# A change to a kernel

A Trainium2 kernel in Tile. Each change is traced through the code before it is run; then its result is given, and at the end why.

## The inputs

From the reference program:

~~~python
D_MODEL = 1024
BATCH = 1
SEQ = 256
DEPTH = 2
HEAD_DIM = 64
A_HEADS = 8
A_KV = 2
B_HEADS = 8
B_KV = 2
C_HEADS = 4
C_KV = 2
C_V_DIM = 2 * HEAD_DIM
WINDOW = 128
BLOCK = 128
GRID_W = 64
ROPE_THETA = 10000.0
NUM_BUCKETS = 32
MAX_DISTANCE = 128
N_BIAS_HEADS = B_HEADS + C_HEADS
D_FF = 2816
N_BRANCH = 3
BRANCH_WIDTH = 512
EPS = 1e-6
A_Q_W = A_HEADS * HEAD_DIM
A_KV_W = A_KV * HEAD_DIM
B_Q_W = B_HEADS * HEAD_DIM
B_KV_W = B_KV * HEAD_DIM
C_Q_W = C_HEADS * 2 * HEAD_DIM
C_K_W = C_KV * 2 * HEAD_DIM
C_V_W = C_KV * C_V_DIM
IN_SIZES = (A_Q_W, A_KV_W, A_KV_W, B_Q_W, B_KV_W, B_KV_W, C_Q_W, C_K_W, C_V_W, N_BRANCH * D_MODEL)
IN_COLS = sum(IN_SIZES)
CTX_LEN = 256
N_MIXERS = 2
N_FNET_LAYERS = (DEPTH + 1) // 2
N_RWKV_LAYERS = DEPTH // 2
N_VRES_LAYERS = N_RWKV_LAYERS - 1
FNET_GROUPS = 4
FNET_GROUP_DIM = D_MODEL // FNET_GROUPS
HEAD_SIZE = 64
N_HEADS = D_MODEL // HEAD_SIZE
D_DECAY_LORA = 64
D_AAA_LORA = 64
D_MV_LORA = 32
D_GATE_LORA = 128
N_DIRS = 2
def setup_inputs(seed=0):
    out = dict(first_inputs(seed))
    for name, value in second_inputs(seed + 1).items():
        if name != "x":
            out[name + "_2"] = value
    return out
def setup_inputs(seed=0):
    import zlib
    import numpy as np
    out = dict(_drawn_inputs(seed))
    spreads = {}
    factors = {'norm_ffn1': 3.62,
     'qnorm_a': 8.0,
     'knorm_a': 8.0,
     'sink_b': 33.778,
     'subln_c': 12.517,
     'norm_ffn2': 4.301,
     'ada_b_2': 4.118,
     'fnet_bo_2': 8.0,
     'rw_w1_2': 4.464,
     'rw_w2_2': 3.807,
     'rw_lnx_w_2': 3.604,
     'rw_lnx_b_2': 39.504}
    for name, (base, spread) in spreads.items():
        noise = np.random.default_rng([zlib.crc32(name.encode()), seed]).standard_normal(out[name].shape)
        drawn = base * np.exp(spread * noise) if base else spread * noise
        out[name] = __import__('jax').numpy.asarray(drawn.astype(out[name].dtype))
    for name, factor in factors.items():
        out[name] = (out[name] * factor).astype(out[name].dtype)
    return out
~~~

## The kernel

This version passes the check below. Parts that the changes do not touch are left out, as marked.

~~~python
import math
from contextlib import ExitStack
import concourse.bass as bass
import concourse.tile as tile
from concourse import mybir
F32 = mybir.dt.float32
F32R = mybir.dt.float32r
BF16 = mybir.dt.bfloat16
U32 = mybir.dt.uint32
AF = mybir.ActivationFunctionType
OP = mybir.AluOpType
AX = mybir.AxisListType
PSUM = bass.MemoryType.PSUM
DRAM = bass.MemoryType.DRAM
T = 256
D = 1024
# ... lines 17 to 26 stand in the diff
    c = {}
    c["ident"] = np.eye(128, dtype=f32)
    c["flip"] = np.ascontiguousarray(np.eye(128, dtype=f32)[::-1])
    rows = np.repeat(np.arange(T // 64), 64).astype(f32)
    cols = np.tile(np.arange(64), T // 64).astype(f32)
    freqs = (f32(10000.0) ** (-np.arange(0, 32, 2, dtype=f32) / f32(32))).astype(f32)
    tabs = []
    for fn, sign in ((np.cos, 1.0), (np.sin, -1.0)):
        r, k = fn(rows[:, None] * freqs), fn(cols[:, None] * freqs)
        tabs.append(np.concatenate([sign * r, r, sign * k, k], axis=1))
# ... lines 37 to 40 left out
    bucket = bucket + np.where(rel > 0, 16, 0)
    c["bucket"] = (bucket[None, :] == np.arange(32)[:, None]).astype(f32)
    wm = np.zeros((12, 512), f32)
    wm[:8, n > 128] = NEG
    c["wmask"] = wm
    ang = 2.0 * np.pi * ((np.arange(T)[:, None] * np.arange(T)[None, :]) % T) / T
    c["dft"] = (np.concatenate([np.cos(ang[:, :129]), -np.sin(ang[:, 1:128]), np.cos(ang), np.sin(ang)], 1) / 16.0).astype(f32)
    r = np.arange(16)
    c["blk"] = np.repeat(np.eye(16, dtype=f32)[:, :, None], 32, 2)
    c["blk4"] = np.repeat((r[:, None] % 4 == np.arange(4)[None, :]).astype(f32)[:, :, None], 32, 2)
# ... lines 51 to 68 stand in the diff
    c["iota"] = np.tile(np.arange(T, dtype=f32), (128, 1))
    c["tok"] = (np.arange(128)[:, None] + 128 * np.arange(2)[None, :]).astype(f32)
    return c
class Net:
    def __init__(self, nc, tc, ins, out, scratch):
        self.nc, self.tc, self.i, self.out, self.scratch = nc, tc, ins, out, scratch
    def load(self, src, shape):
        ring = self.ring
        if isinstance(ring, list):
            (a, na), (b, nb) = ring
# ... lines 79 to 97 left out
    def mm(self, out, lhsT, rhs, start=True, stop=True):
        self.nc.tensor.matmul(out, lhsT, rhs, start=start, stop=stop)
    def tr(self, out, in_):
        n = in_.shape[0]
        self.nc.tensor.transpose(out, in_, self.ident[:n, :n])
    def rsqrt(self, out, in_, scale, eps):
        nc = self.nc
        nc.vector.tensor_scalar(out, in_, scale, eps, op0=OP.mult, op1=OP.add)
# ... lines 106 to 117 left out
    def feature_vec(self, src, name, n=8):
# ... lines 119 to 142 left out
    def halves_T(self, tiles, n, scale=None):
# ... lines 144 to 147 left out
            p = self.ps.tile([128, n, 128], F32, name="tr", bufs=PB["tr"])
# ... lines 149 to 156 left out
            pt = [self.ps.tile([128, 512], F32, name="mm", bufs=PB["mm"]) for _ in range(2)]
# ... lines 158 to 169 left out
    def ffn(self, x, g, win, wout):
# ... lines 171 to 175 left out
        for f in range(11):
            pt = [self.ps.tile([128, 2, 256], F32, name="mm", bufs=PB["mm"]) for _ in range(2)]
            for kh in range(2):
                raw = self.ring.tile([128, 4, 2, 256], F32, name="raw")
                for q in range(2):
                    c0 = q * FF + f * 256
# ... lines 182 to 210 left out
    def bias_table(self):
# ... lines 212 to 214 left out
        oh, wm, rows, flip = raw[:32, :512], raw[:12, 512:1024], raw[:12, 1024:1536], raw[:, 1536:1664]
# ... lines 216 to 220 left out
        p = self.ps.tile([12, 512], F32, name="mm", bufs=PB["mm"])
# ... lines 222 to 232 left out
                p = self.ps.tile([128, 512], F32, name="mm", bufs=PB["mm"])
# ... lines 234 to 242 left out
        nm = self.small.tile([128, 2], F32, name="nm")
        src = p
# ... lines 245 to 265 left out
    def copy(self, o, p):
        self._flip ^= 1
        if self._flip:
            self.nc.scalar.copy(o, p)
        else:
            self.nc.vector.tensor_copy(o, p)
# ... lines 272 to 276 left out
        rh = []
# ... lines 278 to 321 left out
        qs = []
# ... lines 323 to 326 left out
                tb = self.small.tile([128, 2, 64], F32, name="rt" + nm)
# ... lines 328 to 371 left out
            py = self.ps.tile([128, 8, 64], F32, name="py", bufs=PB["py"])
# ... lines 373 to 398 left out
        qs = []
# ... lines 400 to 423 left out
        qs = []
# ... lines 425 to 432 left out
            py = self.ps.tile([128, 4, 128], F32, name="py", bufs=PB["py"])
# ... lines 434 to 454 left out
            r = self.small.tile([128, 4], F32, name="rc")
# ... lines 456 to 474 left out
            self.bias = b1.tile([128, 12, 384], F32, name="bias")
# ... lines 476 to 493 left out
    def final_norm(self, x, g, dst=None):
# ... lines 495 to 518 left out
                p = self.ps.tile([128, 512], F32, name="mm", bufs=PB["mm"])
# ... lines 520 to 542 left out
    def ada_row(self, l, m, r, pool, bufs=2):
        o = pool.tile([128, D], F32, name="gB", bufs=bufs)
        src = self.scratch["ada"][l, r, m * D:(m + 1) * D]
# ... lines 546 to 561 left out
            p = self.ps.tile([128, 2, T], F32, name="fq", bufs=NB["fq"])
# ... lines 563 to 571 left out
            p = self.ps.tile([128, 2, T], F32, name="fq", bufs=NB["fq"])
# ... lines 573 to 576 left out
            z = fa.tile([128, 2, T], F32, name="fz", bufs=NB["fz"])
# ... lines 578 to 595 left out
        for nm, shape in (("blk", [16, 512]), ("blk4", [16, 128]), ("grpsel", [16, 4]), ("tok", [128, 2]), ("iota", [128, T])):
# ... lines 597 to 609 left out
        rt = pool.tile([128, 8, 16], F32, name="rt" + name)
# ... lines 611 to 613 left out
        p = self.ps.tile([128, 16], F32, name="tr", bufs=PB["tr"])
        for k in range(8):
            self.mm(p, sb[:, k], rt[:, k], k == 0, k == 7)
        c = pool.tile([128, 16], F32, name="rc" + name)
# ... lines 618 to 620 left out
    def route(self, l, r, x, tp, tb, router, xs, gt):
        nc = self.nc
        s, a = self.mods[l, 1, r]
        rt, rc = router
        xT = [tp.tile([128, 4, T], F32, name="b4", bufs=2) for _ in range(2)]
        for k2 in range(4):
            p = self.ps.tile([128, 2, T], F32, name="rt", bufs=NB["rt"])
# ... lines 628 to 633 left out
        p = self.ps.tile([128, 2, 16], F32, name="tr", bufs=PB["tr"])
# ... lines 635 to 638 left out
        nm = self.small.tile([128, 2], F32, name="rnm")
# ... lines 640 to 642 left out
        nc.vector.tensor_reduce(nm, av, axis=AX.X, op=OP.max)
        nc.vector.tensor_sub(av, av, bc(nm))
        nc.scalar.activation(av, av, AF.Exp)
        nc.vector.tensor_reduce(nm, av, axis=AX.X, op=OP.add)
# ... lines 647 to 649 left out
        p = self.ps.tile([16, T], F32, name="tr", bufs=PB["tr"])
# ... lines 651 to 664 left out
        ohp = self.ps.tile([128, 512], F32, name="rt", bufs=NB["rt"])
# ... lines 666 to 677 left out
        oh = [tp.tile([128, 512], F32R, name="oh", bufs=2) for _ in range(2)]
        for e in range(0, 16, 8):
            es = slice(e * 32, (e + 8) * 32)
            for t in range(2):
                nc.vector.tensor_scalar(oh[t][:, es], ohp[:, es], tb["tok"][:, t:t + 1], None, op0=OP.is_equal)
            for k2 in range(4):
                p = self.ps.tile([128, 2, T], F32, name="rt", bufs=NB["rt"])
                for kk in range(2):
# ... lines 686 to 690 left out
                    pv = p[:, kk].rearrange("p (e s) -> p e s", s=32)
# ... lines 692 to 696 left out
        p = self.ps.tile([128, 2, 4], F32, name="tr", bufs=PB["tr"])
        for n, src in enumerate((idf, vals)):
# ... lines 699 to 702 left out
    def first_layer(self, parts):
        nc, i, far = self.nc, self.i, self.far
        xs2 = (self.x, self.ctx)
        with ExitStack() as es, ExitStack() as right:
            pool = lambda name, bufs, e=es, **k: e.enter_context(self.tc.tile_pool(name=name, bufs=bufs, reuse_waits="tile", **k))
            ra = pool("ring", NB["ra"])
# ... lines 709 to 712 left out
            if "m0" in parts:
                xs = mp.tile([128, 8, 16, 64], F32, name="xs")
                gt = [mp.tile([128, 2, 4], F32, name=f"gt{r}") for r in range(2)]
                tb = self.route_tables(mp)
            with ExitStack() as e2:
                tp = pool("tp", 1, e2)
                if "f" in parts:
                    with ExitStack() as er:
# ... lines 721 to 726 left out
                        with ExitStack() as ea:
# ... lines 728 to 743 left out
                            if "m0" in parts:
                                rt = [self.router(mp, 0, r, str(r), mp) for r in range(2)]
# ... lines 746 to 748 left out
                elif "m0" in parts:
                    rt = [self.router(mp, 0, r, str(r), mp) for r in range(2)]
# ... lines 751 to 756 left out
    def experts(self, l, streams, xs, gt, iota, mp):
        nc, i = self.nc, self.i
        ns = len(streams)
        M = 32 * ns
# ... lines 761 to 763 left out
        wg, wu, wd = (i[n][l] for n in ("moe_wg_2", "moe_wu_2", "moe_wd_2"))
        gB = [self.ada_row(l, 5, r, mp) for r in range(ns)]
        for e in range(16):
            ps = []
            for m in (wg, wu):
                p = self.ps.tile([128, 512], F32, name="mm", bufs=PB["mm"])[:, :w]
# ... lines 770 to 779 left out
            p = self.ps.tile([128, 4, 128], F32, name="tr", bufs=PB["tr"])
# ... lines 781 to 784 left out
            py = self.ps.tile([128, 512], F32, name="mm", bufs=PB["mm"])[:, :w]
# ... lines 786 to 796 left out
            for c in range(ct):
                for r in range(ns):
                    p0 = c * M + r * 32
                    cs = slice(c * w, (c + 1) * w)
# ... lines 801 to 803 left out
            for r, x in enumerate(streams):
# ... lines 805 to 807 left out
                for t in range(2):
                    for hh in range(2):
                        cs = slice(hh * 512, (hh + 1) * 512)
                        p = self.ps.tile([128, 512], F32, name="rt", bufs=NB["rt"])
                        self.mm(p, ot[:, t * 128:(t + 1) * 128], stg[r][:, cs])
                        nc.vector.tensor_add(x[t][:, cs], x[t][:, cs], p)
    def bank(self, pool, srcs, name, tag="tr"):
        nc = self.nc
        rows = pool.tile([128, 128], F32, name="brows", bufs=1)
        out, n0 = [], 0
        for src in srcs:
# ... lines 819 to 827 left out
    def cp(self, eng, out, in_):
        if eng == 0:
            self.nc.gpsimd.tensor_scalar(out, in_, 1.0, None, op0=OP.mult)
        elif eng == 1:
            self.nc.vector.tensor_copy(out, in_)
        else:
            self.nc.scalar.copy(out, in_)
    def pmul(self, out, a, b):
        self.nc.gpsimd.tensor_mul(out, a, b)
    def rwkv(self, es, experts):
        nc, i = self.nc, self.i
        pool = lambda name, bufs, **k: es.enter_context(self.tc.tile_pool(name=name, bufs=bufs, reuse_waits="tile", **k))
# ... lines 840 to 846 stand in the diff
        w["mix"], w["a0"], w["kk"], w["ka"], w["rk"] = self.bank(rp, [
            flat(i["rw_mix_2"][0]), flat(i["rw_a0_2"][0]), i["rw_kk_2"][0], i["rw_ka_2"][0], flat(i["rw_rk_2"][0])], "rbank")
        w["a0h"] = rp.tile([128, 16], F32, name="a0h")
        nc.vector.tensor_scalar(w["a0h"], w["a0"], 0.5, None, op0=OP.mult)
        w["ka2"] = rp.tile([128, 8], F32, name="ka2")
        nc.vector.tensor_scalar(w["ka2"], w["ka"], -1.0, 2.0, op0=OP.mult, op1=OP.add)
        w["rkh"] = rp.tile([128, 8, 2], F32, name="rkh")
        for q in range(2):
            nc.vector.tensor_scalar(w["rkh"][:, :, q], w["rk"], 0.5, w["halfsel"][:, q:q + 1], op0=OP.mult, op1=OP.mult)
        w["nln2"] = rp.tile([128, 1], F32, name="nln2")
# ... lines 857 to 859 left out
        with ExitStack() as es1:
            jp = es1.enter_context(self.tc.tile_pool(name="jp", bufs=1, reuse_waits="tile"))
            self.hl = es1.enter_context(self.tc.tile_pool(name="hl", bufs=NB["rh"], reuse_waits="tile"))
            self.ring = es1.enter_context(self.tc.tile_pool(name="ring", bufs=NB["rr"], reuse_waits="tile"))
            for nm, shape in (("hsum", [128, 32]), ("hback", [128, 4, 128])):
                w[nm] = jp.tile(shape, F32, name=nm)
# ... lines 866 to 869 left out
        self.far.close()
        self.psx.close()
        yp = pool("yp", 1)
        y = yp.tile([128, 2, D], F32, name="y")
# ... lines 874 to 893 stand in the diff
            turn = 0
            for hpp in range(4):
                f0 = hpp * 256
                g = {}
                q = nc.sync if hpp else nc.gpsimd
                for nm, src in (("w2", i["rw_w2_2"]), ("a2", i["rw_a2_2"])):
                    g[nm] = w[nm][hpp % NW]
                    for d in range(2):
                        q.dma_start(g[nm][d * 64:(d + 1) * 64, d], src[0, d, :, f0:f0 + 256])
                g["w0"] = gp.tile([128, 2, 256], F32, name="w0", bufs=2)
                src = i["rw_w0_2"][0]
                q.dma_start(g["w0"], bass.AP(tensor=src.tensor, offset=src.offset + f0, ap=[[0, 128], [D, 2], [1, 256]]))
# ... lines 906 to 913 stand in the diff
                    for r in (1, 0):
                        st = self.rwkv_group(gp, hpp, d, r, g, y, st, turn)
                        turn += 2
                self.rwkv_norm(gp, hpp, g, y)
# ... lines 918 to 920 left out
        for t in range(2):
            nc.sync.dma_start(self.x[t], self.scratch["x"][t * 128:(t + 1) * 128])
# ... lines 923 to 930 left out
    def rwkv_project(self, rp, jp, xs):
# ... lines 932 to 934 left out
        for r, x in enumerate(xs):
# ... lines 936 to 947 left out
            def diff(c0, c1, step, line):
                n = abs(step)
                for c in range(c0, c1):
# ... lines 951 to 953 left out
                    far = slice(0, line - n) if step < 0 else slice(n, line)
# ... lines 955 to 966 left out
            o = jp.tile([128, 2 * T], F32, name="mk", bufs=3)[:, :ns * T]
# ... lines 968 to 973 left out
                hi = jp.tile([128, 2 * T], F32R, name="mh", bufs=NB["mh"])[:, :ns * T]
# ... lines 975 to 987 left out
            p = self.ps.tile([128, 512], F32, name="mm", bufs=PB["mm"])[:, :ns * T]
# ... lines 989 to 1017 left out
        def put_k(n, ps):
            ts = []
            sums = self.ps.tile([128, 512], F32, name="mm", bufs=PB["mm"])
            for b, p in enumerate(ps):
                hp = 4 * n + b
                t = jp.tile([128, 2, 2, T], F32, name="pk", bufs=NB["pk"])
                pv = p.rearrange("p (r t) -> p r t", t=T)
# ... lines 1025 to 1036 left out
                q = self.ps.tile([128, 2, T], F32, name="mm", bufs=PB["mm"])
# ... lines 1038 to 1041 left out
        def project_v():
            m = halves(3, 2)
            for n in range(2):
                ps = [self.ps.tile([128, 512], F32, name="acc", bufs=PB["acc"]) for _ in range(4)]
                for kh in range(2):
# ... lines 1047 to 1049 left out
                    for rt in range(4):
                        for k in range(4):
                            kk = kh * 4 + k
                            self.mm3(ps[rt], [q[:, rt * 128:(rt + 1) * 128] for q in m[kk]], wt[k], kk == 0, kk == 7)
                for rt in range(4):
                    t = jp.tile([128, 512], F32, name="pv", bufs=2)
                    self.copy(t, ps[rt])
                    nc.sync.dma_start(self.scratch["rv"][rt, :, n * 512:(n + 1) * 512], t)
        lora("w", 1, 2)
        lora("a", 4, 2)
        project_T(2, i["rw_wk_2"][0], 2, put_k)
        project_T(0, i["rw_wr_2"][0], 1, put_r)
        lora("g", 5, 1)
# ... lines 1063 to 1077 stand in the diff
        sg = gp.tile([128, 2, 256], F32, name="sg2", bufs=2)
        nc.vector.tensor_add(sg, p, g["w0"][:, d, None].to_broadcast([128, 2, 256]))
# ... lines 1080 to 1091 stand in the diff
            for t in range(2):
# ... lines 1093 to 1245 stand in the diff
        nc.vector.tensor_scalar(cc, lb[:, :, :16], w["hsel"][:, 0:1], None, op0=OP.mult)
        nc.vector.scalar_tensor_tensor(cc, lb[:, :, 16:], w["hsel"][:, 1:2], cc, op0=OP.mult, op1=OP.add)
        zc = gp.tile([128, 8, 16], F32, name="zc", bufs=2)
        nc.vector.tensor_copy(zc, w["id16"][:, None].to_broadcast([128, 8, 16]))
        dr = self.scratch["cc"][turn % 4]
        nc.sync.dma_start(dr, cc)
        rows = gp.tile([128, 16, 8, 16], F32, name="rows", bufs=NB["rows"])
        nc.sync.dma_start(rows, bass.AP(tensor=dr.tensor, offset=dr.offset, ap=[[2048, 8], [0, 16], [1, 2048]]))
        for n in range(15):
            j = n if d == 0 else 15 - n
            ts = slice(j + 1, 16) if d == 0 else slice(0, j)
            tm = gp.tile([128, 8, 16], F32, name="tm", bufs=2)
            nc.vector.tensor_mul(tm[:, :, :15 - n], rows[:, j, :, ts], zc[:, :, j:j + 1].to_broadcast([128, 8, 15 - n]))
            nc.vector.tensor_sub(zc[:, :, ts], zc[:, :, ts], tm[:, :, :15 - n])
        zb = gp.tile([128, 8, 32], F32, name="zb", bufs=2)
        xb = gp.tile([128, 8, 32], F32, name="xb", bufs=2)
        nc.vector.tensor_mul(zb.rearrange("p u (a t) -> p u a t", t=16), zc[:, :, None, :].to_broadcast([128, 8, 2, 16]),
                             w["hsel"][:, None, :, None].to_broadcast([128, 8, 2, 16]))
        nc.vector.transpose(xb.rearrange("p u t -> p (u t)"), zb.rearrange("p u t -> p (u t)"))
        e = gp.tile([128, 8, 32], F32, name="e16", bufs=1)
        p = self.ps.tile([128, 8, 32], F32, name="lv", bufs=NB["lv"])
        for u in range(8):
# ... lines 1268 to 1273 stand in the diff
            for b in b32:
                self.mm(px[b, u], zb[b, u], e[b, u])
        for u in range(8):
            for b in b32:
# ... lines 1278 to 1324 stand in the diff
        fs = slice(hpp * 256, (hpp + 1) * 256)
        hd = lambda z: z.rearrange("p t (h d) -> p t h d", d=64)
        bc = lambda z: z[:, :, :, None].to_broadcast([128, 2, 4, 64])
        rows = gp.tile([128, 2, 256], F32, name="lnx", bufs=1)
        for n, nm in enumerate(("rw_lnx_w_2", "rw_lnx_b_2")):
            src = i[nm][0]
            nc.sync.dma_start(rows[:, n], bass.AP(tensor=src.tensor, offset=src.offset + hpp * 256, ap=[[0, 128], [1, 256]]))
        g2 = gp.tile([128, 256], F32, name="g2", bufs=1)
        nc.sync.dma_start(g2, i["rw_g2_2"][0, :, fs])
        p = self.ps.tile([128, 2, 256], F32, name="pp", bufs=NB["pp"])
# ... lines 1335 to 1342 left out
        yv = y[:, :, fs]
        mu = self.small.tile([128, 2, 4], F32, name="mu")
        va = self.small.tile([128, 2, 4], F32, name="va")
        nc.vector.tensor_reduce(mu, hd(yv), axis=AX.X, op=OP.add)
# ... lines 1347 to 1355 left out
    def rwkv_out(self, gB, x, y):
        yT = self.xT([y[:, t] for t in range(2)], None)
        def put(t, n, p):
            cs = slice(n * 512, (n + 1) * 512)
# ... lines 1360 to 1363 left out
    def second_block(self, parts):
        if "f" in parts or "m0" in parts:
            self.first_layer(parts)
        with ExitStack() as es:
# ... lines 1368 to 1371 left out
            if "m1" in parts:
# ... lines 1373 to 1378 left out
                gt = [mp.tile([128, 2, 4], F32, name="gt0")]
                tb = self.route_tables(mp)
                with self.tc.tile_pool(name="tp", bufs=1, reuse_waits="tile") as tp:
# ... lines 1382 to 1389 left out
        self.ps = self.psx.enter_context(self.tc.tile_pool(name="ps", bufs=1, space=PSUM, reuse_waits="tile"))
# ... lines 1391 to 1394 left out
    def rows(self, name, src):
        pool = self.far.enter_context(self.tc.tile_pool(name=name, bufs=1, side="right", reuse_waits="tile"))
# ... lines 1397 to 1405 left out
        self.far = ExitStack()
# ... lines 1407 to 1428 left out
def kernel(**inputs):
# ... lines 1430 to 1440 left out
    scratch = {n: nc.dram_tensor(n + "_scratch", s, F32).ap() for n, s in SCRATCH.items()}
# ... lines 1442 to 1445 left out
~~~

## The check

Each version is built for the chip and then run in the instruction-level simulator with its race detector on. The run must end, and the outputs must be finite and agree with the reference within bounds. A version can fail by a data race, a semaphore race, a deadlock, NaN or inf, wrong values, a read of memory that it has not written, or a refusal by the build. The simulator fills memory that was never written with NaN and refuses most reads of bytes that still belong to an earlier tile. Tile gives a tile its slot at its first write; tiles of one tag take their slots in the order in which the code first writes them, while other ready work may be reordered; a deadlock over slots is found when the kernel is built.

## Change 1, to the kernel above

~~~diff
--- before.py
+++ after.py
@@ -17,10 +17,10 @@
 FF = 2816
 EPS = 1e-6
 NEG = -1e30
-NB = {"oh": 3, "rh": 3, "mh": 10, "pk": 4, "rr": 3, "c1": 0, "c2": 0, "c3": 0, "mk": 0, "mc": 0, "bt": 0, "fq": 2, "rt": 2, "ra": 3, "rb": 8, "fz": 1, "rc": 12, "fh": 1, "fl": 3, "aw": 2, "ff": 1, "fe": 0, "fx": 0, "fat": 0, "r1": 4, "h1": 4, "wu": 4, "nat": 2, "lb": 4, "lk": 1, "li": 2, "z": 2, "xi": 1, "bdm": 2, "ar": 2, "pf": 2, "pp": 3, "ou": 2, "lv": 1, "rows": 1, "tr": 1}
+NB = {"g": 2, "uv": 2, "st": 8, "oh": 3, "rh": 3, "mh": 10, "pk": 4, "rr": 3, "c1": 0, "c2": 0, "c3": 0, "mk": 0, "mc": 0, "bt": 0, "fq": 2, "rt": 2, "ra": 3, "rb": 8, "fz": 1, "rc": 12, "fh": 1, "fl": 3, "aw": 2, "ff": 1, "fe": 0, "fx": 0, "fat": 0, "r1": 4, "h1": 4, "wu": 4, "nat": 2, "lb": 4, "lk": 1, "li": 2, "z": 2, "xi": 1, "bdm": 2, "ar": 2, "pf": 2, "pp": 3, "ou": 2, "lv": 1, "rows": 1, "tr": 1}
 TRN = "pp"
 PB = {"acc": 4, "mm": 3, "tr": 1, "at": 3, "py": 1}
-NBZ, NW = 2, 1
+NBZ, NW, NZ = 2, 1, 2
 SCRATCH = {"x": (T, D), "ada": (2, 2, 6 * D), "rows": (12, 512), "rk": (8, 128, 5, T), "rv": (4, 128, D), "cc": (4, 128, 128)}
 def make_constants(np):
     f32 = np.float32
@@ -51,18 +51,19 @@
     c["grpsel"] = (r[:, None] // 4 == np.arange(4)[None, :]).astype(f32)
     p = np.arange(128)
     before = p[:, None] < p[None, :]
+    same = p[:, None] // 64 == p[None, :] // 64
     tri, msk, m16 = [], [], []
     for b in (before, before.T):
         incl = b | (p[:, None] == p[None, :])
-        tri.append(incl * (-0.5 * math.exp(-0.5)))
-        msk.append(np.concatenate([b, incl], 1))
+        tri.append((incl & same) * (-0.5 * math.exp(-0.5)))
+        msk.append(np.tile(np.concatenate([b[:64, :64], incl[:64, :64]], 1), (2, 1)))
         m16.append(np.stack([(b & (p[:, None] // 16 != p[None, :] // 16))[i, i // 32 * 32:][:32] for i in p]))
     c["tri"] = np.stack(tri, 1).astype(f32)
     c["msk"] = np.stack(msk, 1).astype(f32)
     c["m16"] = np.stack(m16, 1).astype(f32)
     c["hsel"] = (p[:, None] % 32 // 16 == np.arange(2)[None, :]).astype(f32)
     c["id16"] = (p[:, None] % 16 == np.arange(16)[None, :]).astype(f32)
-    c["half"] = (p[:, None] // 64 == p[None, :] // 64).astype(f32)
+    c["eye2"] = (p[:, None] % 64 == np.arange(64)[None, :]).astype(f32)
     c["hsum"] = (p[:, None] // 64 == np.arange(32)[None, :]).astype(f32)
     c["hback"] = np.stack([(p[:, None] - 32 * b == p[None, :] // 64) for b in range(4)], 1).astype(f32)
     c["halfsel"] = (p[:, None] // 64 == np.arange(2)[None, :]).astype(f32)
@@ -840,7 +841,7 @@
         self.open_ps()
         rp = pool("rp", 1)
         self.rw = w = {}
-        for nm, shape in (("half", [128, 128]), ("halfsel", [128, 2])):
+        for nm, shape in (("eye2", [128, 64]), ("halfsel", [128, 2])):
             w[nm] = rp.tile(shape, F32, name=nm)
             nc.sync.dma_start(w[nm], i["c_" + nm])
         flat = lambda z: z.rearrange("a b -> (a b)")
@@ -874,20 +875,20 @@
         with ExitStack() as es2:
             self.ps = es2.enter_context(self.tc.tile_pool(name="psg", bufs=1, space=PSUM, reuse_waits="tile"))
             gp = es2.enter_context(self.tc.tile_pool(name="gp", bufs=1, reuse_waits="tile"))
-            for nm, shape in (("tri", [128, 2, 128]), ("msk", [128, 2, 256]), ("m16", [128, 2, 32]), ("hsel", [128, 2]),
+            for nm, shape in (("tri", [128, 2, 128]), ("msk", [128, 2, 128]), ("m16", [128, 2, 32]), ("hsel", [128, 2]),
                               ("id16", [128, 16])):
                 w[nm] = gp.tile(shape, F32, name=nm)
                 nc.gpsimd.dma_start(w[nm], i["c_" + nm])
-            w["ee"] = [[gp.tile([128, 2, 129], F32, name=f"ee{d}{n}") for n in range(2)] for d in range(2)]
+            w["ee"] = [[gp.tile([128, 4, 65], F32, name=f"ee{d}{n}") for n in range(2)] for d in range(2)]
+            w["z"] = [[gp.tile([128, 8, 128], F32, name=f"z{d}{n}") for n in range(NZ)] for d in range(2)]
             for d in range(2):
                 for e in w["ee"][d]:
-                    nc.vector.memset(e[:, :, d * 128:d * 128 + 1], 1.0)
-            w["sbd"] = [yp.tile([128, 2, 2, 64], F32, name=f"sbd{t}") for t in range(2)]
-            for t in range(2):
-                nc.vector.memset(w["sbd"][t], 0.0)
+                    nc.vector.memset(e[:, :, d * 64:d * 64 + 1], 1.0)
+                for z in w["z"][d]:
+                    nc.gpsimd.memset(z, 0.0)
             for nm in ("w2", "a2"):
                 w[nm] = [gp.tile([128, 2, 256], F32, name=f"{nm}{n}") for n in range(NW)]
-            w["btz"] = [gp.tile([128, 2, 2, T], F32, name=f"btz{n}") for n in range(NBZ)]
+            w["btz"] = [gp.tile([128, 2, 2 * T], F32, name=f"btz{n}") for n in range(NBZ)]
             for t in w["w2"] + w["a2"] + w["btz"]:
                 for q in range(2):
                     nc.gpsimd.memset(t[64 - q * 64:128 - q * 64, q], 0.0)
@@ -906,8 +907,8 @@
                 for r, j0, j1 in ((1, 3, 5), (0, 0, 3)):
                     g["op", r] = gp.tile([128, 2, j1 - j0, 256], F32, name=f"op{r}", bufs=1)
                     q.dma_start(g["op", r], self.scratch["rk"][2 * hpp:2 * hpp + 2, :, j0:j1].rearrange("h p j t -> p h j t"))
-                g["v"] = yp.tile([128, 4, 256], F32, name="vt", bufs=2)
-                nc.sync.dma_start(g["v"], self.scratch["rv"][:, :, f0:f0 + 256].rearrange("r p f -> p r f"))
+                g["v"] = yp.tile([128, 2, 256], F32, name="vt", bufs=2)
+                nc.sync.dma_start(g["v"], self.scratch["rv"][:2, :, f0:f0 + 256].rearrange("r p f -> p r f"))
                 g["ks"] = {}
                 for d in range(2):
                     st = None
@@ -1063,15 +1064,23 @@
         project_v()
     def rwkv_group(self, gp, hpp, d, r, g, y, st, turn):
         nc, w = self.nc, self.rw
-        order = (0, 1) if d == 0 else (1, 0)
-        last = 127 if d == 0 else 0
+        order = (0, 1, 2, 3) if d == 0 else (3, 2, 1, 0)
+        last = 63 if d == 0 else 0
         f0 = hpp * 256
         mask = w["msk"][:, d]
         op = g["op", r]
         na = 2 if r == 0 else 1
-        vv = lambda n, t: g["v"][:, 2 * r + t, n * 64:(n + 1) * 64]
-        chain = lambda t: not (r == 0 and t == order[1])
-        first = lambda t: r == 1 and t == order[0]
+        heads = [(hp, q, slice(q * 64, (q + 1) * 64)) for hp in range(2) for q in range(2)]
+        own = [slice(0, 64), slice(64, 128)]
+        chain = order[:3] if r == 0 else order
+        later = order[:3] if r == 0 else order[1:]
+        c0, c1 = min(chain), max(chain) + 1
+        m0, m1 = min(later), max(later) + 1
+        uv = gp.tile([128, 2, 2, 2, 128], F32, name=f"uv{r}", bufs=NB["uv"])
+        for a in range(2):
+            src = self.scratch["rv"][2 * r:2 * r + 2, own[a], f0:f0 + 256].rearrange("t p (h f) -> p h t f", h=2)
+            for hp in range(2):
+                nc.sync.dma_start(uv[own[1 - a], hp, :, a], src[:, hp])
         p = self.ps.tile([128, 2, 256], F32, name="pf", bufs=NB["pf"])
         for t in range(2):
             self.mm(p[:, t], w["lw"][:, r, t * 128:(t + 1) * 128], g["w2"][:, d])
@@ -1080,12 +1089,10 @@
         nc.scalar.activation(sg, sg, AF.Tanh, scale=0.5)
         nc.vector.tensor_scalar(sg, sg, 1.0, None, op0=OP.add)
         ar = gp.tile([128, 2, 2, na, 128], F32, name=f"ar{r}", bufs=NB["ar"] if r == 0 else 2)
-        bkn = gp.tile([128, 2, 2 if r else 1, 2, 128], F32, name=f"bkn{r}", bufs=NB["nat"])
+        bkn = gp.tile([128, 2, 2, 2, 128], F32, name=f"bkn{r}", bufs=NB["nat"])
         aln = gp.tile([128, 2, 2, 2, 128], F32, name=f"aln{r}", bufs=NB["nat"])
-        pc = gp.tile([128, 2, 2], F32, name="pc", bufs=3)
-        LB = gp.tile([128, 8, 128], F32, name="lb", bufs=NB["lb"])
-        LK = gp.tile([128, 8, 128], F32, name="lk", bufs=NB["lk"])
-        LI = gp.tile([128, 2, 8, 128], F32, name="li", bufs=NB["li"]) if r == 0 else None
+        pc = gp.tile([128, 2, 4], F32, name="pc", bufs=3)
+        G = gp.tile([128, 16, na * 64], F32, name=f"tri{r}", bufs=NB["g"])
         for hp in range(2):
             k = hpp * 2 + hp
             p = self.ps.tile([128, 2, 128], F32, name="pf", bufs=NB["pf"])
@@ -1093,153 +1100,149 @@
                 self.mm(p[:, t], sg[:, t, hp * 128:(hp + 1) * 128], w["tri"][:, d])
             pa = self.ps.tile([128, T], F32, name="pf", bufs=NB["pf"])
             self.mm(pa, g["a2"][:, d, hp * 128:(hp + 1) * 128], w["la"][:, r])
-            nc.scalar.activation(pc[:, hp], p[:, :, last], AF.Exp)
-            e3 = gp.tile([128, 2, 128], F32, name="e3", bufs=2)
-            nc.scalar.activation(e3, p, AF.Exp, scale=-1.0, bias=w["nln2"])
+            p4 = p.rearrange("p t (a c) -> p (t a) c", c=64)
+            nc.scalar.activation(pc[:, hp], p4[:, :, last], AF.Exp)
+            e3 = gp.tile([128, 4, 64], F32, name="e3", bufs=2)
+            nc.scalar.activation(e3, p4, AF.Exp, scale=-1.0, bias=w["nln2"])
             ee = w["ee"][d][hp]
-            nc.scalar.activation(ee[:, :, 1 - d:129 - d], p, AF.Exp)
+            nc.scalar.activation(ee[:, :, 1 - d:65 - d], p4, AF.Exp)
             th = gp.tile([128, T], F32, name="th", bufs=2)
             nc.scalar.activation(th, pa, AF.Tanh, scale=0.5, bias=w["a0h"][:, d * 8 + k:d * 8 + k + 1])
             keep = r == 0 and d == 0
-            bk = gp.tile([128, 2, T], F32, name="bk0" if keep else "bk", bufs=2)
-            nc.vector.scalar_tensor_tensor(bk[:, 0], th, 1.0, op[:, hp, 0], op0=OP.add, op1=OP.mult)
+            bk = gp.tile([128, 4, 2, 64], F32, name="bk0" if keep else "bk", bufs=2)
+            bk4 = bk.rearrange("p (t a) s c -> p t (a s) c", a=2)
+            tok = lambda z: z.rearrange("p (t a c) -> p t a c", t=2, a=2)
+            for a in range(2):
+                nc.vector.scalar_tensor_tensor(bk4[:, :, 3 * a], tok(th)[:, :, a], 1.0, tok(op[:, hp, 0])[:, :, a], op0=OP.add, op1=OP.mult)
             nc.gpsimd.tensor_scalar(th, th, w["ka"][:, k:k + 1], w["ka2"][:, k:k + 1], op0=OP.mult, op1=OP.add)
-            self.pmul(bk[:, 1], th, op[:, hp, na])
+            self.pmul(bk4[:, :, 1:3], tok(th), tok(op[:, hp, na]))
             if keep:
-                g["ks"][hp] = bk
+                g["ks"][hp] = bk4
             elif r == 0:
                 ks = g["ks"][hp]
-                nc.gpsimd.tensor_add(ks[:, 1], bk[:, 1], ks[:, 1])
+                nc.gpsimd.tensor_add(ks[:, :, 1:3], bk4[:, :, 1:3], ks[:, :, 1:3])
             for n in range(na):
-                c0 = n ^ d
-                nc.vector.tensor_mul(ar[:, hp, :, n], ee[:, :, c0:c0 + 128], op[:, hp, n].rearrange("p (t c) -> p t c", t=2))
-            bt = gp.tile([128, 2, T], F32, name="bt", bufs=2)
-            (nc.gpsimd if hp < NB["bt"] else nc.vector).tensor_mul(bt, bk, e3.rearrange("p t c -> p (t c)")[:, None].to_broadcast([128, 2, T]))
+                e0 = n ^ d
+                nc.vector.tensor_mul(ar[:, hp, :, n].rearrange("p t (a c) -> p t a c", a=2),
+                                     ee.rearrange("p (t a) c -> p t a c", a=2)[..., e0:e0 + 64], tok(op[:, hp, n]))
+            bt = gp.tile([128, 4, 2, 64], F32, name="bt", bufs=2)
+            nc.vector.tensor_mul(bt, bk, e3[:, :, None].to_broadcast([128, 4, 2, 64]))
+            btf = bt.rearrange("p c s t -> p (c s t)")
             for t in range(2):
                 p = self.ps.tile([128, 3, 128], F32, name=TRN, bufs=NB[TRN])
-                ts = slice(t * 128, (t + 1) * 128)
-                if chain(t):
-                    self.tr(p[:, 0], bt[:, 0, ts])
-                    self.tr(p[:, 1], bt[:, 1, ts])
-                if not first(t):
-                    self.tr(p[:, 2], ar[:, hp, t, 0])
-                if chain(t):
-                    nc.scalar.copy(bkn[:, hp, t * r], p[:, :2])
-                if not first(t):
-                    nc.scalar.copy(aln[:, hp, t, 0], p[:, 2])
-            qs = [slice(q * 64, (q + 1) * 64) for q in range(2)]
+                a0, a1 = max(c0 - 2 * t, 0), min(c1 - 2 * t, 2)
+                for a in range(a0, a1):
+                    c = 2 * t + a
+                    self.tr(p[:, a], btf[:, c * 128:(c + 1) * 128])
+                self.tr(p[:, 2], ar[:, hp, t, 0])
+                nc.scalar.copy(bkn[:, hp, t, a0:a1], p[:, a0:a1])
+                nc.scalar.copy(aln[:, hp, t, 0], p[:, 2])
+            btz = w["btz"][(turn + hp) % NBZ]
+            nc.scalar.copy(btz[:64, 0], btf[:64])
+            nc.vector.tensor_copy(btz[64:, 1], btf[64:])
             if r == 0:
-                for m, dst in enumerate((LB, LK)):
-                    ps = [self.ps.tile([128, 2, 2, 128], F32, name="pp", bufs=NB["pp"]) for q in range(2)]
-                    for t in range(2):
-                        for q in range(2):
-                            self.mm(ps[q][:, t].rearrange("p a c -> p (a c)"), bt[qs[q], m, t * 128:(t + 1) * 128],
-                                    ar[qs[q], hp, t].rearrange("p a c -> p (a c)"))
-                    for q, p in enumerate(ps):
-                        n = hp * 2 + q
-                        for a, o in enumerate((dst, LI[:, m])):
-                            nc.vector.tensor_mul(o[:, 2 * n:2 * n + 2], p[:, :, a],
-                                                 mask[:, None, a * 128:(a + 1) * 128].to_broadcast([128, 2, 128]))
+                for q in range(2):
+                    n = hp * 2 + q
+                    p = self.ps.tile([128, 4, 2, 64], F32, name="pp", bufs=NB["pp"])
+                    for c in range(4):
+                        self.mm(p[:, c], btz[:, q, c * 128:(c + 1) * 128], ar[:, hp, c // 2, :, own[c % 2]])
+                    nc.vector.tensor_mul(G[:, 4 * n:4 * n + 4], p.rearrange("p c a t -> p c (a t)"),
+                                         mask[:, None].to_broadcast([128, 4, 128]))
             else:
-                ps = [self.ps.tile([128, 2, 2, 128], F32, name="pp", bufs=NB["pp"]) for q in range(2)]
-                for m in range(2):
-                    for t in range(2):
-                        for q in range(2):
-                            self.mm(ps[q][:, m, t], bt[qs[q], m, t * 128:(t + 1) * 128], ar[qs[q], hp, t, 0])
-                for q, p in enumerate(ps):
-                    n = hp * 2 + q
-                    for m, dst in enumerate((LB, LK)):
-                        nc.vector.tensor_mul(dst[:, 2 * n:2 * n + 2], p[:, m], mask[:, None, :128].to_broadcast([128, 2, 128]))
+                p = self.ps.tile([128, 8, 64], F32, name="pp", bufs=NB["pp"])
+                for q in range(2):
+                    for c in range(4):
+                        self.mm(p[:, q * 4 + c], btz[:, q, c * 128:(c + 1) * 128], ar[:, hp, c // 2, 0, own[c % 2]])
+                nc.vector.tensor_mul(G[:, 8 * hp:8 * hp + 8], p, mask[:, None, :64].to_broadcast([128, 8, 64]))
         p = self.ps.tile([128, 2, 4, 64], F32, name="pp", bufs=NB["pp"])
-        for t in range(2):
-            for n in range(4):
-                self.mm(p[:, t, n], LK[:, 2 * n + t], vv(n, t))
+        for c in range(4):
+            t, a = divmod(c, 2)
+            for n, (hp, q, qs) in enumerate(heads):
+                far = own[1 - a]
+                self.mm(p[own[a], t, n], G[far, 4 * n + c, :64], uv[far, hp, t, a, qs])
         self.copy(aln[:, :, :, 1].rearrange("p h t c -> p t h c"), p.rearrange("p t (h q) v -> p t h (q v)", h=2))
         if r == 0 and d == 1:
             for hp in range(2):
                 k = hpp * 2 + hp
-                ks = g["ks"][hp]
-                self.pmul(ks[:, 1], ks[:, 1], op[:, hp, 1])
+                ks = g["ks"][hp][:, :, 1:3]
+                self.pmul(ks, ks, op[:, hp, 1].rearrange("p (t a c) -> p t a c", t=2, a=2))
                 p = self.ps.tile([128, 2, 2], F32, name="pp", bufs=NB["pp"])
                 for t in range(2):
-                    self.mm(p[:, t], ks[:, 1, t * 128:(t + 1) * 128], w["rkh"][:, k])
+                    self.mm(p[:, t], ks[:, t].rearrange("p a c -> p (a c)"), w["rkh"][:, k])
                 nc.vector.tensor_copy(w["bonus"][:, :, 2 * k:2 * k + 2], p)
-        Z = self.rwkv_inverse(gp, d, LB, turn // 2)
-        wu = {}
-        for t in order:
-            c0 = 1 if first(t) else 0
+        Z = self.rwkv_inverse(gp, d, G, turn // 2)
+        W = {}
+        for t in (0, 1) if d == 0 else (1, 0):
             p = self.ps.tile([128, 2, 2, 2, 64], F32, name="ou", bufs=NB["ou"])
-            for n in range(4):
-                hp, q = divmod(n, 2)
-                self.mm(p[:, hp, c0:, q], Z[:, n * 2 + t], aln[:, hp, t, c0:, q * 64:(q + 1) * 64])
-            o = gp.tile([128, 2, 2, 128], F32, name="wu", bufs=NB["wu"])
-            nc.scalar.activation(o[:, :, c0:], p[:, :, c0:].rearrange("p h c q v -> p h c (q v)"), AF.Copy, scale=-1.0)
-            wu[t] = o
-        for t in order:
-            if not chain(t):
+            for n, (hp, q, qs) in enumerate(heads):
+                self.mm(p[:, hp, :, q], Z[:, n * 2 + t], aln[:, hp, t, :, qs])
+            pv = p.rearrange("p h c q v -> p h c (q v)")
+            W[t] = gp.tile([128, 2, 128], F32, name="wu", bufs=NB["wu"])
+            nc.scalar.activation(W[t], pv[:, :, 0], AF.Copy, scale=-1.0)
+            for a in range(2):
+                nc.scalar.activation(uv[own[a], :, t, a], pv[own[a], :, 1], AF.Copy, scale=-1.0)
+        p = self.ps.tile([128, 4, 2, 64], F32, name="ou", bufs=NB["ou"])
+        for c in sorted(chain):
+            t, a = divmod(c, 2)
+            for hp, q, qs in heads:
+                self.mm(p[qs, c, hp], bkn[:, hp, t, a, qs], uv[:, hp, t, a, qs])
+        C = gp.tile([128, 4, 2, 64], F32, name="cs", bufs=2)
+        nc.vector.tensor_mul(C[:, c0:c1], p[:, c0:c1], pc.rearrange("p h c -> p c h")[:, c0:c1, :, None].to_broadcast([128, c1 - c0, 2, 64]))
+        p = self.ps.tile([128, 4, 2, 64], F32, name="ou", bufs=NB["ou"])
+        for c in sorted(later):
+            t, a = divmod(c, 2)
+            for hp, q, qs in heads:
+                self.mm(p[qs, c, hp], W[t][own[a], hp, qs], bkn[own[a], hp, t, a, qs])
+        M = gp.tile([128, 4, 2, 64], F32, name="mt", bufs=2)
+        nc.vector.tensor_add(M[:, m0:m1], p[:, m0:m1], w["eye2"][:, None, None].to_broadcast([128, m1 - m0, 2, 64]))
+        S = {}
+        for c in order:
+            S[c] = st
+            if c not in chain:
                 continue
-            u = wu[t]
-            pct = pc[:, :, t]
+            if c not in later:
+                st = C[:, c]
+                continue
             p = self.ps.tile([128, 2, 64], F32, name="ou", bufs=NB["ou"])
+            for hp, q, qs in heads:
+                self.mm(p[qs, hp], M[qs, c, hp], st[qs, hp])
+            s2 = gp.tile([128, 2, 64], F32, name="st", bufs=NB["st"])
             for hp in range(2):
-                for q in range(2):
-                    qs = slice(q * 64, (q + 1) * 64)
-                    self.mm(p[qs, hp], bkn[:, hp, t * r, 0, qs], u[:, hp, 1, qs], True, False)
-                    self.mm(p[qs, hp], bkn[:, hp, t * r, 1, qs], vv(2 * hp + q, t), False, True)
-            s2 = gp.tile([128, 2, 64], F32, name="st", bufs=4)
-            nc.vector.tensor_mul(s2, p, pct[:, :, None].to_broadcast([128, 2, 64]))
-            if not first(t):
-                p = self.ps.tile([128, 2, 128], F32, name="ou", bufs=NB["ou"])
-                for hp in range(2):
-                    self.mm(p[:, hp], u[:, hp, 0], bkn[:, hp, t * r, 0])
-                mt = gp.tile([128, 2, 128], F32, name="mt", bufs=2)
-                nc.vector.tensor_mul(mt, p, w["half"][:, None].to_broadcast([128, 2, 128]))
-                p = self.ps.tile([128, 2, 64], F32, name="ou", bufs=NB["ou"])
-                for hp in range(2):
-                    self.mm(p[:, hp], mt[:, hp], st[:, hp])
-                for src in (st, p):
-                    for hp in range(2):
-                        nc.vector.scalar_tensor_tensor(s2[:, hp], src[:, hp], pct[:, hp:hp + 1], s2[:, hp], op0=OP.mult, op1=OP.add)
+                nc.vector.scalar_tensor_tensor(s2[:, hp], p[:, hp], pc[:, hp, c:c + 1], C[:, c, hp], op0=OP.mult, op1=OP.add)
             st = s2
-            if not first(t):
-                tn = order[0] if r == 1 else order[1]
-                for q in range(2):
-                    qs = slice(q * 64, (q + 1) * 64)
-                    nc.gpsimd.tensor_scalar(w["sbd"][tn][qs, :, q], st[qs], 1.0, None, op0=OP.mult)
         if r == 1:
             return st
         p = self.ps.tile([128, 2, 2, 128], F32, name="ou", bufs=NB["ou"])
-        for hp in range(2):
-            for t in range(2):
-                for q in range(2):
-                    qs = slice(q * 64, (q + 1) * 64)
-                    self.mm(p[qs, hp, t], wu[t][:, hp, 0, qs], LI[:, 0, (hp * 2 + q) * 2 + t])
+        for c in range(4):
+            t, a = divmod(c, 2)
+            for n, (hp, q, qs) in enumerate(heads):
+                self.mm(p[qs, hp, t, own[a]], W[t][own[a], hp, qs], G[own[a], 4 * n + c, 64:])
         gt = gp.tile([128, 2, 2, 128], F32, name="gt", bufs=1)
         nc.vector.tensor_add(gt, p, ar[:, :, :, 1])
-        for t in order:
+        for t in (0, 1) if d == 0 else (1, 0):
             p = self.ps.tile([128, 2, 2, 64], F32, name="ou", bufs=NB["ou"])
-            for hp in range(2):
-                self.mm(p[:, hp].rearrange("p q v -> p (q v)"), gt[:, hp, t],
-                        w["sbd"][t][:, hp].rearrange("p q v -> p (q v)"), True, False)
-                for q in range(2):
-                    n = hp * 2 + q
-                    self.mm(p[:, hp, q], LI[:, 0, n * 2 + t], wu[t][:, hp, 1, q * 64:(q + 1) * 64], False, False)
-                    self.mm(p[:, hp, q], LI[:, 1, n * 2 + t], vv(n, t), False, q == 1)
+            for a in (0, 1) if d == 0 else (1, 0):
+                c = 2 * t + a
+                for n, (hp, q, qs) in enumerate(heads):
+                    self.mm(p[own[a], hp, q], gt[qs, hp, t, own[a]], S[c][qs, hp], True, False)
+                    self.mm(p[own[a], hp, q], G[:, 4 * n + c, 64:], uv[:, hp, t, a, qs], False, True)
             yv = y[:, t, f0:f0 + 256]
             pf = p.rearrange("p h q v -> p (h q v)")
             if d == 0:
                 nc.scalar.copy(yv, pf)
             else:
                 nc.vector.tensor_add(yv, yv, pf)
-    def rwkv_inverse(self, gp, d, LB, turn):
+    def rwkv_inverse(self, gp, d, G, turn):
         nc, w = self.nc, self.rw
         b32 = [slice(b * 32, (b + 1) * 32) for b in range(4)]
+        G = G.rearrange("p (u a) c -> p u a c", a=2)
+        part = lambda n, m: G[b32[n], :, n // 2, m % 2 * 32:m % 2 * 32 + 32]
         lb = gp.tile([128, 8, 32], F32, name="lb32", bufs=1)
         for n, b in enumerate(b32):
             if n % 2:
-                nc.scalar.copy(lb[b], LB[b, :, b])
+                nc.scalar.copy(lb[b], part(n, n))
             else:
-                self.cp(NB["c1"], lb[b], LB[b, :, b])
+                self.cp(NB["c1"], lb[b], part(n, n))
         m16 = gp.tile([128, 8, 32], F32, name="m32", bufs=2)
         self.pmul(m16, lb, w["m16"][:, d, None].to_broadcast([128, 8, 32]))
         cc = gp.tile([128, 8, 16], F32, name="cc", bufs=2)
@@ -1268,6 +1271,7 @@
             for b in b32:
                 self.mm(p[b, u], m16[b, u], xb[b, u])
         nc.scalar.copy(e, p)
+        pairs = [(2 * n + d, 2 * n + 1 - d) for n in range(2)]
         pxz = self.ps.tile([128, 2, 8, 32], F32, name="lv", bufs=NB["lv"])
         px, pz = pxz[:, 0], pxz[:, 1]
         for u in range(8):
@@ -1278,47 +1282,25 @@
                 self.mm(pz[b, u], e[b, u], zb[b, u])
         nc.vector.tensor_sub(xb, xb, px)
         nc.vector.tensor_sub(zb, zb, pz)
-        z = LB
+        z = w["z"][d][turn % NZ]
         for n, b in enumerate(b32):
             if n % 2:
                 nc.scalar.copy(z[b, :, b], zb[b])
             else:
                 self.cp(NB["c2"], z[b, :, b], zb[b])
-        pairs = [(b32[2 * n + d], b32[2 * n + 1 - d]) for n in range(2)]
-        half = slice(d * 64, d * 64 + 64)
         ev = gp.tile([128, 8, 32], F32, name="e32", bufs=1)
         pe = self.ps.tile([128, 8, 32], F32, name="lv", bufs=NB["lv"])
         for u in range(8):
-            for F, G in pairs:
-                self.mm(pe[G, u], LB[F, u, G], xb[F, u])
-        for F, G in pairs:
-            self.copy(ev[G], pe[G])
-        x = gp.tile([128, 8, 64], F32, name="x64", bufs=1)
-        nc.gpsimd.memset(x[half], 0.0)
-        pxz = self.ps.tile([128, 2, 8, 32], F32, name="lv", bufs=NB["lv"])
-        px, pz = pxz[:, 0], pxz[:, 1]
-        F, G = pairs[d]
+            for f, h in pairs:
+                self.mm(pe[b32[h], u], part(f, h)[:, u], xb[b32[f], u])
+        for f, h in pairs:
+            self.copy(ev[b32[h]], pe[b32[h]])
+        pz = self.ps.tile([128, 8, 32], F32, name="lv", bufs=NB["lv"])
         for u in range(8):
-            self.mm(px[G, u], zb[G, u], ev[G, u])
-        for u in range(8):
-            for f, g in pairs:
-                self.mm(pz[f, u], ev[g, u], zb[g, u])
-        f0 = (F.start % 64, G.start % 64)
-        nc.scalar.activation(x[G, :, f0[0]:f0[0] + 32], px[G], AF.Copy, scale=-1.0)
-        for b, o in ((F, f0[0]), (G, f0[1])):
-            self.cp(NB["c3"], x[b, :, o:o + 32], xb[b])
-        for f, g in pairs:
-            nc.scalar.activation(z[f, :, g], pz[f], AF.Copy, scale=-1.0)
-        F, G = half, slice(64 - d * 64, 128 - d * 64)
-        ev = gp.tile([128, 8, 64], F32, name="e64", bufs=1)
-        pe = self.ps.tile([128, 8, 64], F32, name="lv", bufs=NB["lv"])
-        for u in range(8):
-            self.mm(pe[G, u], LB[F, u, G], x[F, u])
-        self.copy(ev[G], pe[G])
-        pz = self.ps.tile([128, 8, 64], F32, name="lv", bufs=NB["lv"])
-        for u in range(8):
-            self.mm(pz[F, u], ev[G, u], z[G, u, G])
-        nc.scalar.activation(z[F, :, G], pz[F], AF.Copy, scale=-1.0)
+            for f, h in pairs:
+                self.mm(pz[b32[f], u], ev[b32[h], u], zb[b32[h], u])
+        for f, h in pairs:
+            nc.scalar.activation(z[b32[f], :, b32[h]], pz[b32[f]], AF.Copy, scale=-1.0)
         return z
     def rwkv_norm(self, gp, hpp, g, y):
         nc, i, w = self.nc, self.i, self.rw
~~~

### Trace

1. The diff, hunk by hunk.
- Constants: `NB` gains `g` 2, `uv` 2, `st` 8, and `NZ` is 2. `tri` becomes block-diagonal, `msk` shrinks to 128 columns per direction, `half` becomes `eye2`.
- `rwkv`: `ee` is `[128, 4, 65]`, four `z` tiles of `[128, 8, 128]` are added, `sbd` goes, `btz` is flattened, `vt` is halved.
- `rwkv_group`: four chunks of 64. New tags `uv0`, `uv1`, `tri0`, `tri1`, `cs`; `bkn0` and `mt` grow; `lb`, `lk`, `li` go. PSUM tags stay `pf`, `pp`, `ou`, `lv`.
- `rwkv_inverse`: reads blocks of G, writes `z`, drops the 64-wide stage (`x64`, `e64`).

2. Do the interleaved B and K halves match? `bk4` indexes (a s). B goes to `3 * a`: 0 is (a0,s0) and 3 is (a1,s1). K goes to 1:3, which is (a0,s1) and (a1,s0). After `self.tr(p[:, a], btf[...])`, B lies on `own[a]` and K on `own[1 - a]`. V is loaded at `uv[own[1 - a], hp, :, a]` and U is written at `uv[own[a], :, t, a]`. The K=128 product therefore forms B'U + K'V. Closed.

3. Chunk ranges. For r=0, d=0 the chain is 0,1,2, so c0=0 and c1=3; t=0 copies a 0:2 and t=1 copies 0:1. For d=1 the chain is 3,2,1; t=0 copies 1:2 and t=1 copies 0:2. For r=1, d=0, `later` is 1,2,3, and chunk 0 takes `st = C[:, c]`. `C[:, c0:c1]` and `M[:, m0:m1]` cover exactly the columns read. No unwritten read arises here.

4. Decay tables. For d=0 the one sits at column 0 and exponentials at 1:65; for d=1 exponentials sit at 0:64 and the one at 64. `e0 = n ^ d` gives 0:64 or 1:65. `last` is 63 or 0, matching the masked `tri`. Closed.

5. `btz`: the memset zeroes rows 64:128 of q=0 and rows 0:64 of q=1. The copies fill the other halves, 512 columns each, as 4·2·64 requires. (turn + hp) % 2 is hp, since `turn` is even.

6. Inverse. `G.rearrange("p (u a) c -> p u a c")` maps 4n+2t+a to u=2n+t. Block n of 32 partitions uses a=n//2, the B half. For d=0 the pairs are (0,1) and (2,3); for d=1 they are (1,0) and (3,2). `z` is kept per direction, so the other off-diagonal blocks keep the memset zero. `lv` has one slot, and each tile is evacuated before the next is written. Closed.

7. PSUM: `pf` 2, `pp` 3, `ou` 2, `lv` 1 make 8 banks. `[128, 4, 2, 64]` is 2048 bytes, one bank.

8. Do row tiles share a bank? `self.mm(p[qs, c, hp], W[t][own[a], hp, qs], bkn[own[a], hp, t, a, qs])` contracts partitions 0:64 for c=0 and 64:128 for c=1, both into the same `p` and the same `qs` quadrants. The PSUM page of the Trainium skill says that writes from different row tiles of one tiling mode into one bank × quadrant collide, and queue order does not separate them. The same shape recurs in the product with `G[own[a], 4 * n + c, 64:]` and in the one with `gt[qs, ...]`. The removed code used one `ps[q]` tile per row half. This is a possible bank conflict at run time.

9. SBUF sum, bytes per partition, while `gp` is open. Constants and `ee`: 1024+1024+256+72+4160 = 6536. `z` 4×4096 gives 22920. `w2`, `a2` 4096, `btz` 8192, `w0` 4096, `op0` 6144, `op1` 4096 give 49544. `uv` 4×4096 gives 65928. `sg2` 4096, `ar` 8192+4096 give 82312. `bkn` 16384, `aln` 16384, `pc` 96 give 115176.

10. Continued. `tri0` 2×8192 and `tri1` 2×4096 give 139752. `e3` 2048, `th` 2048, `bk` and `bk0` 8192, `bt` 4096 give 156136. `wu`, `cs`, `mt`, `st` at 4096 each give 172520; `gt` 2048 gives 174568. Inverse: `lb32` 1024, `m32` 2048, `cc` 1024, `rows` 8192, `tm` 1024, `zc` 1024, `zb` 2048, `xb` 2048, `e16` 1024, `e32` 1024 give 195048. `lnx` 2048 and `g2` 1024 give 198120. In `yp`, `y` 8192 and `vt` 4096 give 210408.

11. What else is live? `w["lw"][:, r, t * 128:(t + 1) * 128]` and `w["la"][:, r]` are read inside the groups, after `jp` has closed. Each covers two rows of 256 columns, 2048 bytes at four bytes an element. The sum is then 214504. Their allocation is in omitted lines, but the reads fix a minimum size. `eye2` 256, `ident` 512, the gate product, `small` and the norm temporaries come on top.

12. The limit. The SBUF page of the Trainium skill gives 224 KiB less 16 KiB of descriptor scratch, about 208 KiB or 212992 bytes. The printed part is 1512 bytes over before the omitted tiles.

13. Does the sum contradict the passing version? Removed: `lb` 16384, `lk` 4096, `li` 16384, `msk` 1024, `sbd` 2048, `vt` 4096, `wu` 4096, `x64`+`e64` 4096, together 52224. Added: G 24576, `uv` 16384, `z` 16384, `bkn0` 4096, `st` 2048, `mt` 2048, `cs` 4096, together 69632. The growth is 17408, with a few bytes more for `ee` and `pc`. The earlier minimum is about 197100, which fits with roughly 15 KiB left for omitted tiles. The counts agree with a passing start.

14. Weighing. The arithmetic of the 64-token chunks holds. Two faults remain: the space total, met at build on every schedule if the limit is 208 KiB, and the shared bank of two row tiles, met only in a run. The space fault comes first. The doubt lies in the exact size of the reserved scratch. The forecast is a refusal by the build for lack of SBUF space.

Verdict before the run: the build refuses it (chance of passing: 36 in 100).

### Result

The version was refused by the build.

~~~text
ValueError: Not enough space for pool "gp" with 199.5625 kb per partition, max_allocated=0 in MemoryType.SB. There was 184.65625 kb per partition left
  Pool allocated at kernel.py:877
  line 1425, in kernel: Net(nc, tc, aps, out, scratch).build()
  line 1389, in build: with ExitStack() as es:
~~~

## Trying a fix

Steps 9 to 14 found this fault. Pool "gp" asks for 199.5625 kb and 184.65625 kb are left, so 14.90625 kb must go. One slot fewer for each of `bkn0`, `bkn1`, `aln0`, `aln1` frees 16 kb and keeps the change's new tiles and counts.

~~~diff
--- before.py
+++ after.py
@@ -1090,6 +1090,6 @@
         nc.vector.tensor_scalar(sg, sg, 1.0, None, op0=OP.add)
         ar = gp.tile([128, 2, 2, na, 128], F32, name=f"ar{r}", bufs=NB["ar"] if r == 0 else 2)
-        bkn = gp.tile([128, 2, 2, 2, 128], F32, name=f"bkn{r}", bufs=NB["nat"])
-        aln = gp.tile([128, 2, 2, 2, 128], F32, name=f"aln{r}", bufs=NB["nat"])
+        bkn = gp.tile([128, 2, 2, 2, 128], F32, name=f"bkn{r}", bufs=1)
+        aln = gp.tile([128, 2, 2, 2, 128], F32, name=f"aln{r}", bufs=1)
         pc = gp.tile([128, 2, 4], F32, name="pc", bufs=3)
         G = gp.tile([128, 16, na * 64], F32, name=f"tri{r}", bufs=NB["g"])
~~~

The pool falls to 183.5625 kb, 1.09375 kb below the space left. Every use of `bkn` and `aln` lies inside its own `rwkv_group` call, before the next first write of that tag, so one slot should bring no circular wait. The refusal hid the run. Steps 2 to 6 hold, but the two row tiles in one bank of step 8 remain, a hazard on the chip that the check may or may not report. A pass is likelier than not. Chance of passing: 80 in 100.

The patched version failed with a data race.

~~~text
PsumBankConflict: PSUM bank conflict (core 0): PE WRITE(ou_15554) and the earlier PE WRITE(ou_15554) both use PSUM bank 7, partitions 0-31, and nothing orders them: the earlier instruction is PE instruction #8636 and engine PE is only synchronized with PE instructions through #8617. PSUM collision: two Tensor Engine matmuls from different row tiles (stationary operands at SBUF partitions 64 and 0, tiling mode 64x64) write the same PSUM bank quadrant (partitions 0-63 and 0-63) without ordering. The PE array runs different row tiles of one tiling mode concurrently; on trn2 this is NRT error 1004 (PSUM_COLLISION) at 4 or more fp32 columns per matmul and silently wrong sums at 1-2 columns. Order the two with a semaphore wait, or put them on different banks. (neuron-cc's scheduler fences such pairs, in a pass concourse does not run; Tile serializes the accesses to each PSUM bank.)
[cut]
~~~

### A second try, on top of the first

The first cure worked: the pool "gp" fits and the run starts. The fault of step 8, which the refusal hid, now shows. PE instruction #8636 and a later one both write `ou_15554` in bank 7, from stationary operands at partitions 64 and 0, and PE is synchronized only through #8617. The report is cut after its explanation. Likely this is the product of `W[t][own[a], hp, qs]`, the first of that kind: `a` picks the row tile while `qs` stays the output quadrant. The product with `G[own[a], 4 * n + c, 64:]` repeats it over `a`, and `gt[qs, hp, t, own[a]]` repeats it over `q`. A repair has to keep each row half in a PSUM tile of its own. The products of 128 rows also get their own tile in the output step.

~~~diff
--- before.py
+++ after.py
@@ -1076,5 +1076,4 @@
         later = order[:3] if r == 0 else order[1:]
         c0, c1 = min(chain), max(chain) + 1
-        m0, m1 = min(later), max(later) + 1
         uv = gp.tile([128, 2, 2, 2, 128], F32, name=f"uv{r}", bufs=NB["uv"])
         for a in range(2):
@@ -1189,11 +1188,14 @@
         C = gp.tile([128, 4, 2, 64], F32, name="cs", bufs=2)
         nc.vector.tensor_mul(C[:, c0:c1], p[:, c0:c1], pc.rearrange("p h c -> p c h")[:, c0:c1, :, None].to_broadcast([128, c1 - c0, 2, 64]))
-        p = self.ps.tile([128, 4, 2, 64], F32, name="ou", bufs=NB["ou"])
-        for c in sorted(later):
-            t, a = divmod(c, 2)
-            for hp, q, qs in heads:
-                self.mm(p[qs, c, hp], W[t][own[a], hp, qs], bkn[own[a], hp, t, a, qs])
         M = gp.tile([128, 4, 2, 64], F32, name="mt", bufs=2)
-        nc.vector.tensor_add(M[:, m0:m1], p[:, m0:m1], w["eye2"][:, None, None].to_broadcast([128, m1 - m0, 2, 64]))
+        M4 = M.rearrange("p (t a) h v -> p t a h v", a=2)
+        for a in range(2):
+            ts = [c // 2 for c in sorted(later) if c % 2 == a]
+            t0, t1 = ts[0], ts[-1] + 1
+            p = self.ps.tile([128, 2, 2, 64], F32, name="ou", bufs=NB["ou"])
+            for t in ts:
+                for hp, q, qs in heads:
+                    self.mm(p[qs, t, hp], W[t][own[a], hp, qs], bkn[own[a], hp, t, a, qs])
+            nc.vector.tensor_add(M4[:, t0:t1, a], p[:, t0:t1], w["eye2"][:, None, None].to_broadcast([128, t1 - t0, 2, 64]))
         S = {}
         for c in order:
@@ -1213,11 +1215,11 @@
         if r == 1:
             return st
-        p = self.ps.tile([128, 2, 2, 128], F32, name="ou", bufs=NB["ou"])
-        for c in range(4):
-            t, a = divmod(c, 2)
-            for n, (hp, q, qs) in enumerate(heads):
-                self.mm(p[qs, hp, t, own[a]], W[t][own[a], hp, qs], G[own[a], 4 * n + c, 64:])
         gt = gp.tile([128, 2, 2, 128], F32, name="gt", bufs=1)
-        nc.vector.tensor_add(gt, p, ar[:, :, :, 1])
+        for a in range(2):
+            p = self.ps.tile([128, 2, 2, 64], F32, name="ou", bufs=NB["ou"])
+            for t in range(2):
+                for n, (hp, q, qs) in enumerate(heads):
+                    self.mm(p[qs, hp, t], W[t][own[a], hp, qs], G[own[a], 4 * n + 2 * t + a, 64:])
+            nc.vector.tensor_add(gt[:, :, :, own[a]], p, ar[:, :, :, 1, own[a]])
         for t in (0, 1) if d == 0 else (1, 0):
             p = self.ps.tile([128, 2, 2, 64], F32, name="ou", bufs=NB["ou"])
@@ -1225,6 +1227,5 @@
                 c = 2 * t + a
                 for n, (hp, q, qs) in enumerate(heads):
-                    self.mm(p[own[a], hp, q], gt[qs, hp, t, own[a]], S[c][qs, hp], True, False)
-                    self.mm(p[own[a], hp, q], G[:, 4 * n + c, 64:], uv[:, hp, t, a, qs], False, True)
+                    self.mm(p[own[a], hp, q], G[:, 4 * n + c, 64:], uv[:, hp, t, a, qs])
             yv = y[:, t, f0:f0 + 256]
             pf = p.rearrange("p h q v -> p (h q v)")
@@ -1233,4 +1234,12 @@
             else:
                 nc.vector.tensor_add(yv, yv, pf)
+        y5 = y[:, :, f0:f0 + 256].rearrange("p t (h q v) -> p t h q v", h=2, q=2)
+        for q in range(2):
+            p = self.ps.tile([128, 2, 2, 64], F32, name="ou", bufs=NB["ou"])
+            for c in range(4):
+                t, a = divmod(c, 2)
+                for hp in range(2):
+                    self.mm(p[own[a], t, hp], gt[own[q], hp, t, own[a]], S[c][own[q], hp])
+            nc.vector.tensor_add(y5[:, :, :, q], y5[:, :, :, q], p)
     def rwkv_inverse(self, gp, d, G, turn):
         nc, w = self.nc, self.rw
~~~

In each of the three products one PSUM tile now takes a single row half, and a reused slot waits for the reader of its last tile, which orders the halves. The value product from `G[far, ...]`, the product of `M` with the state and those in `rwkv_inverse` keep one row tile per quadrant. `ou` keeps two slots and SBUF stays as it was. The output is summed in SBUF, so only rounding differs. A wrong value elsewhere could still be hidden. Chance of passing: 80 in 100.

The patched version passed the check.

The pass confirms that the pool fits and that no bank conflict remains in the check; the patched version was not run on a chip. The patch cures both faults. It gives up the second slot of `bkn` and `aln`, and the output's accumulation in PSUM. No run tested the three splits apart. The second cause's "has to keep each row half in a PSUM tile of its own" is too strong: the message also allows "a semaphore wait".

## Why change 1 failed

The rule that a pool must fit in the space left comes from the first message; the slot arithmetic comes from the code. Before the change the tiles fitted: those that it frees make 52224 bytes, those that it adds 69632, and `ee`, `pc` and `eye2` bring the net growth to 17232.

The second rule is in the PSUM page of the Trainium skill: two TensorE writes from different row tiles of one tiling mode must not meet in one bank and quadrant. Queue order does not keep them apart. Before the change, the 64-row products of `bt` and `ar` had one `ps[q]` tile per row half. The products behind `mt`, `gt` and the output contracted all 128 rows, with the mask `half` and the block-diagonal `sbd` keeping the heads apart. The change removed both and cut these products to 64 rows, except the output's product of `G[:, 4 * n + c, 64:]` with `uv`, which keeps 128.

On a chip. The build refuses this version, so no program exists and nothing reaches a chip.

The trace in hindsight. The forecast was right. Steps 9 to 14 decided it. Recounted, the printed `gp` tiles make 198120 bytes against 204352 in the message; tiles in left-out lines and padding likely account for the 6232 between them. Steps 11 and 12 rested partly on left-out lines and showed an excess of only 1512 bytes; the message gives 15264. It settles step 14's doubt: the space was short. Step 13 left out `half` and `eye2`: that exchange frees 256 bytes, so the net growth is 17232 bytes and not a little above 17408. This does not change the forecast. The refusal hid the bank fault of step 8, and the run after the first try showed it. The patched version uses one `ou` tile per `a` for `M` and `gt`, one per `q` for the state products of the output, and one per `t` for its products of 128 rows.

To carry over. When a change adds tiles or splits a tag by stream, multiply every tag's bytes by its `bufs`, net the removals against the additions, and compare the growth with the free space of a nearly full pool. When it cuts a product to fewer rows, check that no PSUM bank and quadrant is written from two row tiles of one tiling mode with no wait between them.
